# A change to a kernel

A Trainium2 kernel in Tile. Each change is traced through the code before it is run; then its result is given, and at the end why.

## The inputs

From the reference program:

~~~python
D_MODEL = 1024
BATCH = 1
SEQ = 256
DEPTH = 2
DEC_BATCH = 1
DEC_SEQ = 1024
PAST_LEN = 256
GRID_W = 64
N_EVEN = (DEPTH + 1) // 2
N_ODD = DEPTH // 2
EPS = 1e-6
ROPE_BASE = 10000.0
NEG_INF = -1e30
Q_BLOCK = 128
A_HEADS = 16
A_KV_HEADS = 4
A_HEAD_DIM = 64
A_WIDTH = A_HEADS * A_HEAD_DIM
A_KV_WIDTH = A_KV_HEADS * A_HEAD_DIM
WINDOW = 128
BLOCK = 128
B_HEADS = 4
B_HEAD_DIM = 256
B_WIDTH = B_HEADS * B_HEAD_DIM
B_CHUNK = 64
B_CONV = 3
C_HEADS = 16
C_NOPE = 64
C_ROPE = 32
C_VDIM = 64
C_Q_RANK = 384
C_KV_RANK = 256
C_WIDTH = C_HEADS * C_VDIM
AB_SIZES = [A_WIDTH, A_KV_WIDTH, A_KV_WIDTH, A_WIDTH, B_WIDTH, B_WIDTH, B_WIDTH, B_WIDTH, B_WIDTH, 4 * B_HEADS]
AB_IN = sum(AB_SIZES)
AB_SPLITS = [sum(AB_SIZES[:i + 1]) for i in range(len(AB_SIZES) - 1)]
C_SIZES = [C_Q_RANK, C_KV_RANK, C_ROPE, C_WIDTH]
C_IN = sum(C_SIZES)
C_SPLITS = [sum(C_SIZES[:i + 1]) for i in range(len(C_SIZES) - 1)]
kernel_name = "hybrid_dit_swa_mlstm_mla_step"
F32 = jnp.float32
~~~

The reference program's inputs, by name, type and shape:

~~~text
x_prompt: float32 [1, 256, 1024]
x_sample: float32 [1, 1024, 1024]
cache_a_k: float32 [1, 1, 256, 4, 64]
cache_a_v: float32 [1, 1, 256, 4, 64]
state_b_mem: float32 [1, 1, 2, 4, 256, 256]
state_b_norm: float32 [1, 1, 2, 4, 256]
state_b_max: float32 [1, 1, 2, 4]
cache_c_kv: float32 [1, 1, 256, 256]
cache_c_krope: float32 [1, 1, 256, 32]
c: float32 [1, 1024]
c_ctx: float32 [1024]
norm_g: float32 [2, 1024]
w_mod: float32 [2, 1024, 3072]
b_mod: float32 [2, 3072]
w_in_ab: float32 [1, 1024, 7696]
sink_a: float32 [1, 16]
conv_b: float32 [1, 3, 2048]
gate_bias_b: float32 [1, 16]
norm_b: float32 [1, 1024]
w_out_ab: float32 [1, 2048, 1024]
w_in_c: float32 [1, 1024, 1696]
q_norm_c: float32 [1, 384]
w_qb_c: float32 [1, 384, 1536]
kv_norm_c: float32 [1, 256]
w_kvb_c: float32 [1, 256, 2048]
w_out_c: float32 [1, 1024, 1024]
final_norm: float32 [1024]
~~~

## The kernel

This version passes the check below. Parts that the changes do not touch are left out, as marked.

~~~python
import itertools
from contextlib import ExitStack
from functools import partial
import numpy as np
import concourse.bass as bass
import concourse.tile as tile
from concourse import mybir
F32 = mybir.dt.float32
F32R = mybir.dt.float32r
BF16 = mybir.dt.bfloat16
AF = mybir.ActivationFunctionType
ALU = mybir.AluOpType
# ... lines 13 to 15 left out
D = 1024
TS = 1024
TP = 256
T = TS + TP
PAST = 256
NT = T // 128
KD = D // 128
# ... lines 23 to 28 left out
def _rope_tables(n_tok, width, grid_w=64, base=10000.0):
    half = width // 4
    f32 = np.float32
    freqs = np.power(f32(base), -(np.arange(half, dtype=f32) / f32(half))).astype(f32)
# ... lines 33 to 36 left out
    for ax in range(2):
        ang = (pos[ax][None, :] * freqs[:, None]).astype(f32)
        c, s = np.cos(ang), np.sin(ang)
        r = ax * 2 * half
        cos[r:r + half] = c
        cos[r + half:r + 2 * half] = c
        sin[r:r + half] = -s
        sin[r + half:r + 2 * half] = s
    reps = 128 // width
    return np.tile(cos, (reps, 1)), np.tile(sin, (reps, 1))
def _constants():
# ... lines 48 to 57 left out
    rst = np.ones((128, T), f32)
# ... lines 59 to 66 left out
class Kern:
# ... lines 68 to 74 left out
    def later(self, f, n=1):
        if self.flow:
            self.flow.later(f, n)
        else:
            f()
# ... lines 80 to 89 left out
    def t(self, pool, shape, dt, tag, bufs=None):
        return pool.tile(shape, dt, tag=tag, name=self.nm(tag), **({"bufs": bufs} if bufs else {}))
    def set_psum(self, **banks):
        for p in getattr(self, "psum", {}).values():
            p.release()
# ... lines 95 to 104 left out
    def psT(self):
        return self.bank("T")
# ... lines 107 to 113 left out
def body(tc, I, O, dbg=None, stop_at=None):
    K = Kern(tc, I, O, dbg)
    with ExitStack() as ctx:
        K.const = ctx.enter_context(tc.tile_pool(name="const", bufs=1))
        K.dram = ctx.enter_context(tc.tile_pool(name="dram", bufs=1, space=DRAM))
        K.left = lambda n: tc.alloc_tile_pool(name=n, bufs=1, side="left", reuse_waits="tile")
        K.right = lambda n: tc.alloc_tile_pool(name=n, bufs=1, side="right", reuse_waits="tile")
        K.set_psum(S=6, T=2)
# ... lines 122 to 125 left out
def pipelined(gens, ahead):
    waiting = []
    for g in gens:
        for use in g:
            waiting.append(use)
            if len(waiting) > ahead:
                waiting.pop(0)()
            yield
    for use in waiting:
        use()
class Flow:
    def __init__(self):
        self.now, self.due = 0, {}
    def later(self, f, n):
        self.due.setdefault(self.now + n, []).append(f)
# ... lines 141 to 143 left out
    def drain(self):
        while self.due:
# ... lines 146 to 151 left out
    K.small = small
    K.ident = small[:, 0, :]
    K.mbf = c.tile([128, 3, 128], BF16, tag="mbf", name="mbf")
# ... lines 155 to 159 left out
    K.vpad = unit[:, 1:5].rearrange("p (a e) -> p a e", a=2)
    K.sel = [unit[:, 1:3], unit[:, 0:2]]
    K.mhalf = c.tile([128, 1], F32, tag="mhalf", name="mhalf")
    nc.vector.memset(K.mhalf, -0.5)
def setup_cond(K, sp):
    nc, c = K.nc, K.const
    K.condT = c.tile([128, 16], F32, tag="condT", name="condT")
# ... lines 167 to 177 left out
    K.gcol = c.tile([128, 16], F32, tag="gcol", name="gcol")
# ... lines 179 to 182 left out
    K.dma(brow, K.I["b_mod"][0, 0:2 * D].rearrange("(k p) -> k p", p=128))
    K.bcol = sp.tile([128, 16], F32, tag="bcol", name="bcol")
# ... lines 185 to 188 left out
    K.modd = [K.t(K.dram, [2, 3 * D], F32, f"modd{l}") for l in range(2)]
    K.A = [None, None]
    K.Bm = [None, None]
def mod_load(K, pool, k):
    ws = []
    for i in range(2):
        w = K.t(pool, [128, KD, 128], F32, "wm", 4)
        f = slice(i * D + k * 128, i * D + (k + 1) * 128)
        K.dma(w, K.I["w_mod"][0, :, f].rearrange("(k p) f -> p k f", p=128))
        ws.append(w)
    return ws
def mod_start(K, pool, k, ws):
    nc, l, c = K.nc, 0, K.const
    if k == 0:
        K.A[l], K.Bm[l] = [c.tile([128, 2, 8], F32, tag=f"{n}{l}", name=f"{n}{l}") for n in "AB"]
# ... lines 204 to 207 left out
    rows = K.t(pool, [2, 256], F32, "mrow", 3)
    nc.scalar.mul(rows, ps[0:2, 0:256], 0.5)
    def columns():
        pc = K.ps()
        for i in range(2):
            K.tr(pc[:, 2 * i:2 * i + 2], rows[:, i * 128:(i + 1) * 128])
        nc.vector.tensor_scalar(K.Bm[l][:, :, k], pc[:, 0:2], K.bcol[:, k:k + 1], None, ALU.add)
        nc.vector.tensor_scalar(K.A[l][:, :, k], pc[:, 2:4], K.bcol[:, 8 + k:9 + k], K.gcol[:, k:k + 1],
                                ALU.add, ALU.mult)
    return columns
def mod_ab(K, l, mv):
    nc, c = K.nc, K.const
    A = c.tile([128, 2, 8], F32, tag=f"A{l}", name=f"A{l}")
    B = c.tile([128, 2, 8], F32, tag=f"B{l}", name=f"B{l}")
    for cd in range(2):
        nc.vector.tensor_copy(B[:, cd, :], mv[:, cd, 0, :])
        nc.vector.scalar_tensor_tensor(A[:, cd, :], mv[:, cd, 1, :], 1.0, K.gcol[:, l * 8:(l + 1) * 8],
                                       ALU.add, ALU.mult)
    K.A[l], K.Bm[l] = A, B
def mod_steps(K, p, blocks, ahead, width=512):
# ... lines 228 to 230 left out
    def ask():
        if parts:
# ... lines 233 to 235 left out
            asked.append(w)
# ... lines 237 to 246 left out
    late = None
    for l, f in blocks:
        acc = K.t(p, [128, 2, width], F32, "macc", 2)
        for k in range(KD):
# ... lines 251 to 258 left out
            if late and k == 5:
                late()
                late = None
            yield
        late = partial(total, l, f, acc)
    if late:
        late()
class DenseBlock:
    def __init__(self, K, wp, cols, fn, bufs, width, src="w_in_ab"):
        self.K, self.wp, self.cols, self.fn, self.bufs, self.width = K, wp, cols, fn, bufs, width
        self.src, self.w, self.wf, self.when, self.asked = K.I[src][0], [], [], [], 0
        self.parts = 2
    def ask(self):
        K, F, a = self.K, sum(n for _, n in self.cols), 2 * self.asked
        wf = K.t(self.wp, [128, 2, self.width], F32, "wf", 2)[:, :, 0:F]
        o = 0
        for c0, n in self.cols:
            K.dma(wf[:, :, o:o + n], self.src[a * 128:(a + 2) * 128, c0:c0 + n].rearrange("(k p) f -> p k f", p=128))
            o += n
        self.asked += 1
        self.wf.append(wf)
    def split(self):
        K, F, wf = self.K, sum(n for _, n in self.cols), self.wf.pop(0)
        for k in range(2):
            wh, wl = [K.t(self.wp, [128, self.width], F32R, n, int(2 * self.bufs))[:, 0:F] for n in ("wh", "wl")]
            K.nc.scalar.copy(wh, wf[:, k])
            K.nc.gpsimd.tensor_sub(wl, wf[:, k], wh.bitcast(F32))
            self.w.append((wh, wl))
    def load(self):
        while len(self.w) < KD:
            if self.asked < KD // 2 and len(self.wf) < 2:
                self.ask()
            else:
                self.split()
    def run(self):
        units = self.fn(self.w)
        if self.K.pairs:
            for half in range(2):
                for u in units[0:2]:
                    u.products(half, 2)
                    yield u.cost / 2
            units = units[2:]
        for u in units:
            n = u.cost * (1 if self.K.pairs else self.parts)
            for i in range(n):
                u.products(i, n)
                yield u.cost / n
class Unit:
    def __init__(self, K, w, fs, F, h, l, done, across):
        self.K, self.w, self.fs, self.F, self.h, self.l, self.done, self.across = K, w, fs, F, h, l, done, across
        self.n = F if across else h.shape[2]
        self.cost = 2 if self.n == 512 else 1
    def products(self, part, n):
        K = self.K
        if not part:
            self.ps = K.ps()
        for k in range(part * KD // n, (part + 1) * KD // n):
# ... lines 316 to 319 left out
        if part == n - 1:
# ... lines 321 to 328 left out
def weave(main, n, side, total, lag=0):
    spent = 0
    for i in range(n):
        next(main, None)
        while spent * n < (i + 1 - lag) * total:
            spent += next(side, total)
    for _ in side:
        pass
class Dense:
# ... lines 338 to 342 left out
    def stream(self, n, step=0):
        for _ in range(n):
            b = self.blocks.pop(0)
            b.load()
            if self.blocks:
                self.blocks[0].load()
            for cost in b.run():
                self.t += cost if step else 0
                while step and self.t >= step:
                    next(self.mods, None)
                    self.t -= step
                yield cost
    def units(self, n):
        for _ in range(n):
            b = self.blocks.pop(0)
            b.load()
            yield from b.run()
    def pump(self, now):
# ... lines 361 to 363 left out
        if b.asked < KD // 2 and len(b.wf) < 2:
            b.ask()
            b.when.append(now + 3)
        if b.wf and len(b.w) < 2 * b.bufs - KD and now >= b.when[0]:
            b.when.pop(0)
            b.split()
def mod_cols(K, l, sp):
    nc = K.nc
    rows = K.t(sp, [32, 128], F32, "modrow", 1)
    for a in range(2):
        K.dma(rows[a * 16:(a + 1) * 16, :], K.modd[l][a, 0:2 * D].rearrange("(k p) -> k p", p=128))
    ps = K.psT()
    K.tr(ps[:, 0:32], rows)
# ... lines 377 to 379 left out
def gate_rows(K, p, l):
    return [gate_row(K, p, l, cd, f"gate{cd}") for cd in range(2)]
def gate_row(K, p, l, cd, tag="gate"):
    t = K.t(p, [128, D], F32, tag, 1)
    K.dma(t, K.modd[l][cd:cd + 1, 2 * D:3 * D].to_broadcast([128, D]))
# ... lines 385 to 392 left out
def hT_chunk(K, l, ci, xs_tiles, tmp_pool):
# ... lines 394 to 396 left out
    A, B = K.A[l], K.Bm[l]
    for k in range(KD):
# ... lines 399 to 402 left out
        nc.vector.tensor_scalar(t[:, 0:N], ps[:, 0:N], A[:, cd, k:k + 1], B[:, cd, k:k + 1], ALU.mult, ALU.add)
# ... lines 404 to 407 left out
def xT_tile(K, x, xT):
    for a in range(0, KD, 4):
# ... lines 410 to 412 left out
        dst, src = xT[:, a:a + 4, :], ps.rearrange("p (k t) -> p k t", k=4)
        if a:
            K.nc.vector.tensor_copy(dst, src)
        else:
            K.nc.scalar.copy(dst, src)
def xT_mod(K, l, ci, k, t):
# ... lines 419 to 421 left out
    nc.vector.tensor_scalar(t, t, K.A[l][:, cd, k:k + 1], K.Bm[l][:, cd, k:k + 1], ALU.mult, ALU.add)
    nc.scalar.copy(hh, t)
    (nc.gpsimd if (k + ci) % 2 else nc.vector).tensor_sub(hl, t, hh.bitcast(F32))
def norm_x(K, pool, x, bufs=5):
    nc = K.nc
    xs = K.t(pool, [128, D], F32, "xs", bufs)
    ss = K.t(pool, [128, 1], F32, "xss", 4)
    nc.scalar.activation(xs, x, AF.Square, accum_out=ss)
    r = rstd_of(K, pool, ss, D, EPS, "xr")
    nc.vector.tensor_scalar(xs, x, r[:, 0:1], None, ALU.mult)
    return xs
def x_src(K, tt):
    if tt < 8:
        return K.I["x_sample"][0, tt * 128:(tt + 1) * 128, :]
    return K.I["x_prompt"][0, (tt - 8) * 128:(tt - 7) * 128, :]
# ... lines 437 to 440 left out
def rope(K, pool, ps, P, tok0, N, tab, rot, eng=None):
# ... lines 442 to 449 left out
def split_out(K, pool, src, P, N, scale, dh, dl, eng=None):
# ... lines 451 to 462 left out
def rope_split(K, pool, ps, t0, N, scale, dh, dl):
# ... lines 464 to 471 left out
    def add():
        nc.vector.tensor_add(t, t, s)
        split = partial(split_to, K, pool, t, 128, N, scale, dh, dl)
        K.later(split) if K.spread else split()
    K.later(first) if K.spread else first()
def split_to(K, pool, src, P, N, scale, dh, dl, l=None):
# ... lines 478 to 491 left out
def vsplit_out(K, pool, src, ng, dst):
# ... lines 493 to 497 left out
    K.dma(dst, t)
def silu2_out(K, pool, ps, N, dst, tag="sz_th"):
# ... lines 500 to 502 left out
    def gate():
        nc.vector.scalar_tensor_tensor(th, th, 1.0, ps[:, 0:N], ALU.add, ALU.mult)
        K.later(lambda: K.dma(dst, th if len(dst.shape) == 2 else th.rearrange("p (c t) -> p c t", t=128)))
    K.later(gate) if K.spread else gate()
def layer_ab(K):
    nc, I = K.nc, K.I
    left, right = K.left, K.right
# ... lines 510 to 513 left out
    d["qh"], d["ql"] = [[dram([256, T], F32R, f"q{s}{g}") for g in range(4)] for s in "hl"]
    d["sza"] = [dram([256, T], F32, f"sza{g}") for g in range(4)]
    d["aT"] = [dram([KD, 128, 128], F32, f"aT{t}") for t in range(NT)]
    d["bT"] = [dram([KD, 128, 128], F32, f"bT{t}") for t in range(NT)]
# ... lines 518 to 521 left out
    hp = right("hT0")
    K.hTh, K.hTl = [], []
    for ci, (t0, N) in enumerate(CHUNKS):
        K.hTh.append(hp.tile([128, KD, N], F32R, tag=f"hh{ci}", name=f"hTh{ci}"))
        K.hTl.append(hp.tile([128, KD, N], F32R, tag=f"hl{ci}", name=f"hTl{ci}"))
    wp = K.wp = right("w0")
    sp = left("start")
    setup_cond(K, sp)
    def load_x(tt):
        x = K.t(sp, [128, D], F32, "xin", 6)
        K.dma(x, x_src(K, tt))
        ss = K.t(sp, [128, 1], F32, "xss", 4)
        jk = K.t(sp, [128, D], BF16, "xjk", 1)
        nc.scalar.activation(jk, x, AF.Square, accum_out=ss)
        r = rstd_of(K, sp, ss, D, EPS, "xr")
# ... lines 537 to 539 left out
    mods = [(0, 2 * D + f) for f in range(0, D, 512)] + [(1, f) for f in range(0, 2 * D, 512)]
    blocks = [DenseBlock(K, wp, [(O_VA, 256), (O_G, 16)], partial(a_values, K, gt), 6, 272)]
    dense = Dense(blocks)
    xT = [sp.tile([128, KD, N], F32, tag=f"xT{ci}", name=f"xT{ci}") for ci, (_, N) in enumerate(CHUNKS)]
    done, ready, late = [], [], []
    def start_x(tt):
        x = load_x(tt)
        ci, i = chunk_of(tt)
        def rest():
            xT_tile(K, x, xT[ci][:, :, i * 128:(i + 1) * 128])
            if i == CHUNKS[ci][1] // 128 - 1:
                ready.append(ci)
# ... lines 552 to 554 left out
    def start_mod(k):
        ws = mod_load(K, sp, k)
        fin = mod_start(K, sp, k, ws)
        def rest():
            fin()
            done.append(k)
            for ci in ready:
# ... lines 562 to 564 left out
    for n, a in enumerate("mxmxmxmxmxmxmxmxxx"):
        late.append(start_x(next(xs)) if a == "x" else start_mod(next(ks)))
        if n == 12:
            blocks[0].load()
        if len(late) > 2:
            late.pop(0)()
    for f in late:
        f()
    sp.release()
    gp = left("gates")
    tp = right("scr")
    K.ring = tp
    K.cvp = right("conv")
    for h in range(4):
        blocks += b_proj(K, wp, tp, h)
    blocks.append(DenseBlock(K, wp, [(O_KA, 256)], partial(a_keys, K), 6, 272))
    qs, zs = zip(*[a_proj(K, wp, g) for g in range(4)])
    blocks += [qs[0], zs[0], qs[1], zs[1], qs[2], qs[3], zs[2], zs[3]]
    zs[3].parts = 4
    mp = left("mod")
    dense.mods = mod_steps(K, mp, mods[0:2], 4)
    K.tp = gtp = left("gtmp")
    dense.run(1, 1)
    weave(gates(K, gp, gtp, gt), 5, dense.stream(1, 1), 10)
    for _ in dense.mods:
        pass
    gtp.release()
    mp.release()
    mp = left("mod1")
    dense.mods = mod_steps(K, mp, mods[2:], 4)
    dense.run(3, 0.9)
    for _ in dense.mods:
        pass
    mod_cols(K, 1, mp)
    mp.release()
    K.tp = tp
    K.y1 = [K.t(K.dram, [128, D], F32, f"y1_{t}") for t in range(NT)]
    K.y2 = [K.t(K.dram, [128, D], F32, f"y2_{t}") for t in range(NT)]
# ... lines 603 to 622 stand in the diff
    with K.tc.manual_schedule():
        K.pairs = True
        beside_memory(K, bp, dense, 23, 230)
        K.pairs, K.spread = False, True
# ... lines 627 to 638 stand in the diff
    p = left("wo2")
    wt = load_wout(K, p, w, range(2, 8))
    for _ in steps:
        pass
    while opened:
        opened.pop().release()
    hp = K.hp1 = right("hT1")
    K.hTh, K.hTl = [], []
    for ci, (t0, N) in enumerate(CHUNKS):
        K.hTh.append(hp.tile([128, KD, N], F32R, tag=f"hh{ci}", name=f"h1Th{ci}"))
        K.hTl.append(hp.tile([128, KD, N], F32R, tag=f"hl{ci}", name=f"h1Tl{ci}"))
    wp = K.w1 = right("w1")
    sp = right("cst")
    K.cblocks = c_blocks(K)
    K.cblocks[0].load()
    xst = []
    for tt in range(NT):
        if tt in (0, 8):
            gate = gate_row(K, p, 0, tt // 8)
        y = out_tile(K, p, [(d["aT"][tt], 2, 5), (d["aT"][tt], 5, 8)], wt, gate, K.y1[tt], 3)
        K.dma(K.y2[tt], y)
        xst.append(norm_x(K, sp, y, 4))
        ci, i = chunk_of(tt)
        if i == CHUNKS[ci][1] // 128 - 1:
            hT_chunk(K, 1, ci, xst, sp)
            xst = []
    sp.release()
    p.release()
def place_wout(K, p, src, wt, stage, halves, lag):
    def split(w, wf):
        wh, wl = w
        K.nc.scalar.copy(wh, wf)
        K.nc.gpsimd.tensor_sub(wl, wf, wh.bitcast(F32))
    for i, row, half in halves:
        if i == len(wt):
            ci, j = divmod(i, 4)
            if not j:
# ... lines 676 to 682 stand in the diff
def load_wout(K, p, src, ks, given=()):
    nc = K.nc
    K.wbufs = 2 * (len(ks) - len(given)) + (1 if len(ks) == 6 else 2)
    out = []
    def split(i, wf, half=None):
        wh, wl, wf = [t if half is None else t[:, half * 512:half * 512 + 512] for t in (*out[i], wf)]
        nc.scalar.copy(wh, wf)
        (nc.gpsimd if K.flow or i % 3 else nc.vector).tensor_sub(wl, wf, wh.bitcast(F32))
    def begin(i, wf):
        out.append(given[i] if i < len(given) else [K.t(p, [128, D], F32R, "w", K.wbufs) for _ in range(2)])
        if K.flow:
            split(i, wf, 0)
            K.later(partial(split, i, wf, 1))
        else:
            split(i, wf)
    for i, k in enumerate(ks):
        wf = K.t(p, [128, D], F32, "w", K.wbufs)
        def ask(i=i, k=k, wf=wf):
            K.dma(wf, src[k * 128:(k + 1) * 128, :])
            K.later(partial(begin, i, wf), 4)
        K.later(ask, 1 + 3 * i)
    return out
def out_tile(K, p, srcs, wt, gate, res, nk, each=None, xb=1, fast=False):
    nc = K.nc
    x = K.t(p, [128, D], F32, "o_x", xb)
    K.dma(x, res)
    y = K.t(p, [128, D], F32, "w", K.wbufs)
    parts = []
    for src in srcs:
        n = sum(src[i + 2] - src[i + 1] for i in range(0, len(src), 3))
        a = K.t(p, [128, nk, 128], F32, "o_a", 2)[:, 0:n, :]
# ... lines 714 to 718 left out
        ah = K.t(p, [128, nk, 128], F32R, "o_ah", 2)[:, 0:n, :]
        al = K.t(p, [128, nk, 128], F32R, "o_al", 2)[:, 0:n, :]
# ... lines 721 to 724 left out
    for n in range(2):
        sl = slice(n * 512, (n + 1) * 512)
        ps = K.ps()
        for i, ((ah, al), (wh, wl)) in enumerate(zip(parts, wt)):
# ... lines 729 to 731 left out
        nc.vector.tensor_mul(y[:, sl], ps, gate[:, sl])
# ... lines 733 to 736 left out
def a_values(K, gt, wt):
# ... lines 738 to 750 left out
    return [unit_N(K, wt, 272, tt, partial(done, tt)) for tt in range(NT)]
def a_keys(K, wt):
# ... lines 753 to 787 left out
    return [unit_T(K, wt, j * 128, ci, partial(done, j, ci)) for j in range(2) for ci in range(3)]
def a_sinks(K, ap):
    nc = K.nc
    K.sink = ap.tile([128, 16], F32, tag="sink", name="sink")
    K.dma(K.sink, K.I["sink_a"].to_broadcast([128, 16]))
def a_proj(K, wp, g):
    d = K.d
    def plain(ps, N, dh, dl):
        split_to(K, K.tp, ps, 128, N, None, dh, dl, l=K.sc(K.tp, [128, 512], F32R, "so_l"))
    def q_done(ci, j, ps):
        t0, N = CHUNKS[ci]
        dst = [d[s][g][j * 128:(j + 1) * 128, t0:t0 + N] for s in ("qh", "ql")]
        K.later(partial(rope_split, K, K.tp, ps, t0, N, None, *dst) if ci < 2 else partial(plain, ps, N, *dst))
# ... lines 801 to 803 left out
    def units(done):
        return lambda wt: [unit_T(K, wt, j * 128, ci, partial(done, ci, j)) for ci in range(3) for j in range(2)]
    q, z = units(q_done), units(z_done)
    return [DenseBlock(K, wp, [(o + g * 256, 256)], f, 6, 272) for o, f in ((O_QA, q), (O_ZA, z))]
class Attention:
    ORDER = (0, 1, 2, 8, 3, 4, 5, 9, 6, 7)
    LEAD = 12
    def __init__(self, K, ap):
        self.K, self.ap = K, ap
        self.kk = [ap.tile([128, 1792], F32R, tag=f"att_k{s}", name=f"att_k{s}") for s in "hl"]
        self.V = ap.tile([128, 14, 128], F32R, tag="att_v", name="att_v")
        self.G = [Group(self, g, b) for g in range(4) for b in self.ORDER]
# ... lines 816 to 822 left out
        self.end = t
# ... lines 824 to 829 left out
        at = lambda tick, f: self.ask.setdefault(tick, []).append(f)
        for n, G in enumerate(self.G):
            at(self.G[n - 1].s0 if n else 0, G.load)
            at(G.t1 - 3, G.load_gate)
        last = lambda g, bs, f: max([f(G) + 1 for G in self.G if G.g == g and G.b in bs], default=0)
        for g in range(4):
            for n, (part, bs, gone) in enumerate((("a", range(5), 1), ("c", range(8), 2), ("b", range(3, 8), 1),
                                                  ("p", (8, 9), 1))):
                at(last(g - gone, bs, lambda G: G.s0 + 3) or 3 * n // 2, partial(self.load_k, g, part))
                at(last(g - gone, bs, lambda G: G.t1 + 2) or 3 + 3 * n // 2, partial(self.load_v, g, part))
    def span(self, g, part):
        return {"a": (0, 0, 4), "b": (4, 4, 4), "c": (8, 8 + 2 * (g % 2), 2), "p": (10, 12, 2)}[part]
    def load_k(self, g, part):
        src, dst, n = [128 * x for x in self.span(g, part)]
        r = (g % 2) * 64
        for t, nm in zip(self.kk, ("kh", "kl")):
            for half in range(2):
                self.K.dma(t[half * 64:half * 64 + 64, dst:dst + n], self.K.d[nm][g // 2][r:r + 64, src:src + n])
    def load_v(self, g, part):
        src, dst, n = self.span(g, part)
        self.K.dma(self.V[:, dst:dst + n, :], self.K.d["vhl"][src:src + n, :, g, :].rearrange("i p d -> p i d"))
    def run(self, pump, extra):
        K, flow = self.K, self.K.flow
        for i in range(self.end + 5):
# ... lines 854 to 864 left out
            if i in self.use:
                G, k = self.use[i]
                G.turn(k)
                G.split(k)
# ... lines 869 to 886 left out
class Group:
    def __init__(self, A, g, b):
        self.A, self.g, self.b = A, g, b
# ... lines 890 to 899 left out
        self.P, self.D = {}, {}
    def load(self):
        K, d, g, b = self.A.K, self.A.K.d, self.g, self.b
        self.q = K.t(self.A.ap, [128, 4, 128], F32R, "att_q", 2)
        for half, nm in enumerate(("qh", "ql")):
            K.dma(self.q[half * 64:half * 64 + 64], d[nm][g][:, b * 128:(b + 1) * 128].rearrange("(h d) t -> d h t", d=64))
    def load_gate(self):
        K, d, g, b = self.A.K, self.A.K.d, self.g, self.b
        self.sz = K.t(self.A.ap, [128, 2, 128], F32, "att_z", 2)
        K.dma(self.sz, d["sza"][g][:, b * 128:(b + 1) * 128].rearrange("(j p) t -> p j t", p=128))
    def scores(self, h):
        K, (kh, kl), b, off, c0 = self.A.K, self.A.kk, self.b, self.off, self.c0
        S = self.D[h] = K.t(K.psum["D"], [128, 1024], F32, "D")
# ... lines 913 to 922 left out
    def peak(self, h):
        K, ap, S = self.A.K, self.A.ap, self.D[h]
# ... lines 925 to 931 left out
    def exp(self, h):
        P, nm, den = self.P[h // 2]
        i = slice(h % 2, h % 2 + 1)
        self.A.K.nc.scalar.activation(P[:, h % 2, 0:self.w + 1], self.D[h][:, self.off:769], AF.Exp,
                                      bias=nm[:, i], accum_out=den[:, i])
    def normal(self, pr):
        P, _, den = self.P[pr]
        nc = self.A.K.nc
        nc.vector.reciprocal(den, den)
        for i in range(2):
            pv = P[:, i, 0:self.w]
            nc.gpsimd.tensor_scalar(pv, pv, den[:, i:i + 1], 1.0, ALU.mult, ALU.mult)
    def turn(self, k):
        K, o = self.A.K, k * 128
        self.T = K.bank("mm")
        for h in range(4):
            K.tr(self.T[:, h * 128:(h + 1) * 128], self.P[h // 2][0][:, h % 2, o:o + 128])
    def split(self, k):
        K, ap = self.A.K, self.A.ap
        ph, pl = [K.t(ap, [128, 512], F32R, n, 2) for n in ("att_ph", "att_pl")]
        K.nc.scalar.copy(ph, self.T)
        K.nc.vector.tensor_sub(pl, self.T, ph.bitcast(F32))
        self.D[k, "p"] = ph, pl
    def weighted(self, k):
        K, kb = self.A.K, self.kbs[k]
        if k == 0:
            self.av = K.psV()
        ph, pl = self.D[k, "p"]
        K.mm(self.av, self.A.V[:, kb, :], ph, k == 0, False)
        K.mm(self.av, self.A.V[:, kb, :], pl, False, k == len(self.kbs) - 1)
    def out(self):
        K, nc, sz = self.A.K, self.A.K.nc, self.sz
        v = self.av.rearrange("p (j r t) -> p j r t", j=2, r=2)
        o = K.t(self.A.ap, [128, 2, 128], F32, "att_o", 2)
        nc.scalar.mul(o[0:64], v[64:128, :, 0, :], 0.5)
        nc.scalar.mul(o[64:128], v[0:64, :, 1, :], 0.5)
        nc.vector.scalar_tensor_tensor(o[0:64], v[0:64, :, 0, :], 0.5, o[0:64], ALU.mult, ALU.add)
        nc.vector.scalar_tensor_tensor(o[64:128], v[64:128, :, 1, :], 0.5, o[64:128], ALU.mult, ALU.add)
        def gated():
# ... lines 971 to 1002 stand in the diff
                m = src[x + 2] - src[x + 1]
                K.dma(a[:, o:o + m, :], src[x][src[x + 1]:src[x + 2]].rearrange("k p t -> p k t"))
# ... lines 1005 to 1035 stand in the diff
        for n, k in [(n, k) for n in range(2) for k in range(2 * nk)]:
            if not k:
                ps[n] = K.ps()
            sl = slice(n * 512, (n + 1) * 512)
            (ah, al), (wh, wl) = T[i]["s"][k // nk], wt[k]
            h, l = ah[:, k % nk, :], al[:, k % nk, :]
            K.mm(ps[n], h, wh[:, sl], k == 0, False)
            K.mm(ps[n], h, wl[:, sl], False, False)
            K.mm(ps[n], l, wh[:, sl], False, k == 2 * nk - 1)
            if n and k % nk == nk - 1:
                K.later(partial(split, i + 1, k // nk))
            if k == 2 * nk - 1:
                K.later(partial(taken, i, n, ps[n]))
            yield
def gates(K, pp, gp, gt):
    nc, I = K.nc, K.I
    cw = gp.tile([48, 128], F32, tag="cwr", name="cwr")
    K.dma(cw, I["conv_b"][0].rearrange("j (k p) -> (j k) p", p=128))
    K.cw = pp.tile([128, 3, 16], F32, tag="cw", name="cw")
    ps = K.psT()
    K.tr(ps[:, 0:48], cw)
    pv = ps[:, 0:48].rearrange("p (j k) -> p j k", j=3)
    nc.vector.tensor_scalar(K.cw[:, :, 0:8], pv[:, :, 0:8], 0.5, None, ALU.mult)
    nc.vector.tensor_scalar(K.cw[:, :, 8:16], pv[:, :, 8:16], 1.0 / 32, None, ALU.mult)
    nb = gp.tile([8, 128], F32, tag="nbr", name="nbr")
    K.dma(nb, I["norm_b"].rearrange("a (k p) -> (a k) p", p=128))
    K.nb = pp.tile([128, 8], F32, tag="nb", name="nb")
    ps = K.psT()
    K.tr(ps[:, 0:8], nb)
    nc.vector.tensor_scalar(K.nb, ps[:, 0:8], 0.5, None, ALU.mult)
    n0 = gp.tile([16, 128], F32, tag="n0r", name="n0r")
    K.dma(n0, I["state_b_norm"][0, 0].rearrange("d h (j p) -> (d h j) p", p=128))
    K.n0 = pp.tile([128, 2, 4, 2, 2], F32, tag="n0", name="n0")
    K.n1 = pp.tile([128, 2, 4, 2], F32, tag="n1", name="n1")
# ... lines 1070 to 1106 left out
    LI = gp.tile([36, T], F32, tag="LI", name="LI")
    LF = gp.tile([36, T], F32, tag="LF", name="LF")
    for src, dst in ((GI, LI), (GF, LF)):
        yield
        for c0, n in ((0, 4), (4, 4), (8, 2)):
# ... lines 1112 to 1114 left out
            nc.scalar.copy(dst[:, c0 * 128:(c0 + n) * 128], ps[0:36, 0:n * 128])
    rst = gp.tile([36, T], F32, tag="rst", name="rst")
# ... lines 1117 to 1121 left out
    B = gp.tile([36, T], F32, tag="gB", name="gB")
    M = gp.tile([36, T], F32, tag="gM", name="gM")
# ... lines 1124 to 1128 left out
    for lo, hi, ini in ((0, TS, True), (TS, T, False)):
        for rows, rev in ((f, False), (b, True)):
            v = [X[rows, lo:hi] for X in (M, LF, LI)]
            if rev:
                v = [X[:, ::-1] for X in v]
            nc.vector.tensor_tensor_scan(v[0], v[1], v[2], m0[rows, :] if ini else 0.0, ALU.add, ALU.max)
    O = K.O["new_state_b_max"]
    K.dma(O[0, 0, 0:1, :].rearrange("a h -> h a"), M[f, T - 1:T])
# ... lines 1137 to 1177 left out
    K.w0 = pp.tile([128, 2, 4, NT], F32, tag="w0b", name="w0b")
# ... lines 1179 to 1181 left out
    yield
    K.cols = []
    for nm, src in (("cv", v), ("cws", ws), ("cem", M)):
# ... lines 1185 to 1189 left out
        K.cols.append(col)
def b_proj(K, wp, tp, h):
    nc, d = K.nc, K.d
    def qk_block(qk, wt):
        pre = [[], []]
        return [unit_T(K, wt, j * 128, ci, lambda ps, ci=ci, j=j: K.later(partial(taken, pre[j], ps, ci, qk, j)))
                for j in range(2) for ci in range(3)]
    def taken(pre, ps, ci, qk, j):
        N = CHUNKS[ci][1]
        p = K.sc(tp, [128, 516], F32, "cpre")
        pre.append(p)
# ... lines 1201 to 1227 left out
    def by_token(f):
        return lambda wt: [unit_N(K, wt, 256, tt, lambda ps, tt=tt: K.later(partial(f, ps, tt))) for tt in range(NT)]
# ... lines 1230 to 1239 left out
    def z_block(wt):
        if h == 3:
            K.cvp.release()
# ... lines 1243 to 1250 left out
        return [unit_T(K, wt, j * 128, ci, partial(done, ci, j)) for ci in range(3) for j in range(2)]
    return [DenseBlock(K, wp, [(o + h * 256, 256)], f, 6, 272) for o, f in
            ((O_QB, partial(qk_block, 0)), (O_KB, partial(qk_block, 1)), (O_VB, by_token(v_split)), (O_OB, by_token(o_tanh)), (O_ZB, z_block))]
class Visit:
    STEPS = ((-7, "load"), (-6, "load_keys"), (-5, "load_scores"), (-5, "load_state"), (-4, "load_other"),
# ... lines 1256 to 1258 left out
             (1, "update"), (6, "gated"), (-3, "decay"), (-2, "decay_split"), (-2, "state_split"), (-1, "split"),
             (1, "normal"), (2, "mixed"), (3, "rms"), (4, "scaled"))
    def __init__(self, K, bp, h, st, kept, c, dr, sample, first, last, other, turn=False):
        self.K, self.bp, self.h, self.st, self.kept = K, bp, h, st, kept
# ... lines 1263 to 1268 left out
    def load(self):
        K, d, h, c, dr = self.K, self.K.d, self.h, self.c, self.dr
        bc = lambda x, n: x.unsqueeze(0).to_broadcast([128, n, 128])
        if self.other or not self.turn:
            self.X = K.t(self.bp, [128, 1028], F32R, "in", 4)
            a = 0 if self.other else 256
            K.dma(self.X[:, a:], d["in"][h][c][:, a:])
            if self.turn:
                self.kept[c] = self
        if self.other:
            self.um = K.t(self.bp, [128, 2, 128], F32, "um", 3)
            K.dma(self.um, bc(d["g"][h, c, dr, 0:2], 2))
        if not self.zero:
            self.wi = K.t(self.bp, [128, 1, 128], F32, "wi", 3)
            K.dma(self.wi, bc(d["g"][h, c, dr, 2:3], 1))
    def part(self, o):
        return self.K.d["st"][self.h][self.c][:, o:o + 256]
    def load_keys(self):
        if not self.other and not self.turn and self.renew:
            self.km = self.K.t(self.bp, [128, 256], F32, "km", 3)
            self.K.dma(self.km, self.part(0))
# ... lines 1290 to 1294 left out
        K, I, h, dr = self.K, self.K.I, self.h, self.dr
# ... lines 1296 to 1299 left out
    def load_other(self):
        if not self.other and not self.turn:
            self.ho = self.K.t(self.bp, [128, 256], F32, "ho", 3)
            self.K.dma(self.ho, self.part(256))
    def load_gate(self):
        if not self.other:
            self.tho = self.K.t(self.bp, [128, 256], F32, "tho", 3)
            self.K.dma(self.tho, self.part(512))
    def load_silu(self):
        if not self.other:
            self.sz = self.K.t(self.bp, [128, 256], F32, "sz", 3)
            self.K.dma(self.sz, self.part(768))
    def masked(self):
        K, nc = self.K, self.K.nc
# ... lines 1314 to 1318 left out
        K, nc = self.K, self.K.nc
# ... lines 1320 to 1335 left out
        K, nc, c, um = self.K, self.K.nc, self.c, self.um
# ... lines 1337 to 1355 left out
    def split(self):
        K, nc = self.K, self.K.nc
# ... lines 1358 to 1370 left out
        K = self.K
# ... lines 1372 to 1391 left out
        K, nc, c = self.K, self.K.nc, self.c
# ... lines 1393 to 1403 left out
        K, nc, out = self.K, self.K.nc, self.H
# ... lines 1405 to 1440 left out
    def keep_keys(self):
        if self.other and not self.turn and self.keyed:
            self.K.dma(self.part(0), self.km)
# ... lines 1444 to 1446 left out
    def keep_out(self):
        if self.other and not self.turn:
            self.K.dma(self.part(256), self.ho)
# ... lines 1450 to 1454 left out
    def store(self):
        if not self.other:
            self.K.dma(self.K.d["bT"][self.c][2 * self.h:2 * self.h + 2].rearrange("j p t -> p j t"),
# ... lines 1458 to 1471 left out
def beside_memory(K, bp, dense, n, total):
    vs = [v for h in range(4) for v in visits(K, bp, h)]
    flow = K.flow
    units, spent = dense.units(n), 0
    lead = -min(o for o, _ in Visit.STEPS)
    slots = lead + 2 * len(vs) + max(o for o, _ in Visit.STEPS)
    for s in range(slots):
        flow.now = s
        for o, name in Visit.STEPS:
            i, odd = divmod(s - lead - o, 2)
# ... lines 1482 to 1484 left out
        while spent * slots < (s + 1) * total:
            spent += next(units, total)
        dense.pump(s)
# ... lines 1488 to 1494 left out
def c_blocks(K):
    d = K.dc = {}
    dram = lambda shape, dt, n: K.t(K.dram, shape, dt, n)
    d["qr"] = [[dram([128, T], F32R, f"cqr{s}{j}") for j in range(4)] for s in range(2)]
    d["kr"] = [dram([32, 1536], F32R, f"ckr{s}") for s in range(2)]
    d["sz"] = [dram([128, T], F32, f"csz{j}") for j in range(8)]
    d["aT"] = [dram([KD, 128, 256], F32, f"caT{c}") for c in range(5)]
    def z_block(z, wt):
# ... lines 1503 to 1505 left out
        return [unit_T(K, wt, j * 128, ci, partial(done, ci, j)) for ci in range(3) for j in range(2)]
    def u_block(b, wt):
        return [unit_N(K, wt, (384, 288)[b], tt, partial(latent, K, b, tt)) for tt in range(NT)]
# ... lines 1509 to 1511 left out
def latent(K, b, tt, ps):
# ... lines 1513 to 1522 left out
    if b and tt >= 8:
        rows = slice((tt - 8) * 128, (tt - 7) * 128)
        K.dma(K.O["new_cache_c_krope"][0, 0, rows, :], u[:, 256:288])
        cko = K.t(p, [128, 256], F32, "cko", 1)
        nc.vector.tensor_mul(cko, u[:, 0:256], K.kvb)
        K.dma(K.O["new_cache_c_kv"][0, 0, rows, :], cko)
# ... lines 1529 to 1537 left out
def kv_latent(K, ci, dst):
    t0, N = CHUNKS[ci] if ci < 3 else (0, 256)
    c, o = ((0, 0), (1, 0), (2, 256), (2, 0))[ci]
    for k in range(2):
# ... lines 1542 to 1545 left out
        split_sb(K, pt[:, 0:N], *[t[c][:, k, o:o + N] for t in dst], scale=None if ci == 3 else K.ncol[:, 3 + k:4 + k])
# ... lines 1547 to 1555 left out
        split_to(K, K.cu2, ps, P, N, None, dh, dl, l=K.t(K.cu2, [128, 512], F32, "rp_t", 2))
# ... lines 1557 to 1567 left out
def split_sb(K, src, h, l, scale=None):
# ... lines 1569 to 1575 left out
def layer_c(K):
    nc, I, d = K.nc, K.I, K.dc
    left, right = K.left, K.right
    lq = left("latq")
    whole = [K.t(lq, [128, 3, T], F32R, "cq", 2) for _ in range(2)]
    cq = K.cq = [[t[:, :, o:o + n] for o, n in CHUNKS] for t in whole]
    cu = left("cu")
    K.szp = right("szp")
# ... lines 1584 to 1587 left out
    K.kvb = cu.tile([128, 256], F32, tag="kvb", name="kvb")
    K.dma(K.kvb, I["kv_norm_c"].to_broadcast([128, 256]))
    K.rtab = cu.tile([128, 2, TS], F32, tag="rtabc", name="rtabc")
    K.cc = cu.tile([128, 2, 288], F32, tag="cc", name="cc")
    dense = Dense(K.cblocks)
# ... lines 1593 to 1595 left out
    dense.run(1)
# ... lines 1597 to 1601 left out
    dense.mods = mod_steps(K, cm, [(1, 2 * D + f) for f in range(0, D, 256)], 4, 256)
    dense.run(3, 0.8)
    for _ in dense.mods:
        pass
    cm.release()
    K.szp.release()
    p = K.cu2 = left("cu2")
# ... lines 1609 to 1616 left out
    K.u = {}
    K.behind = {(0, 5): [partial(q_latent, K, 0)], (0, 9): [partial(q_latent, K, 1)], (1, 1): [partial(q_latent, K, 2)]}
    for n in range(8):
        K.behind[1, n + 2] = [partial(q_rope, K, wr, n % 4, n // 4)]
    K.behind[1, 5].append(partial(k_rope, K, 0))
    K.behind[1, 9].append(partial(k_rope, K, 1))
    dense.run(2)
    K.w1.release()
    K.hp1.release()
# ... lines 1626 to 1637 left out
    p.release()
    cu.release()
    ap = C.ap = left("catt")
# ... lines 1641 to 1649 left out
    K.set_psum(S=3, T=3, V=1, mm=1)
# ... lines 1651 to 1653 left out
    def start_fin():
        for pool in (sets[1], sets[0], wp, lp):
            pool.release()
        p = fin["p"] = right("fin")
        more = [K.t(lq, [128, 3, D], F32R, "cq", 2) for _ in range(2)]
        fin["w"] = load_wout(K, p, I["w_out_c"][0], range(KD), [[t[:, k, :] for t in more] for k in range(3)])
        fin["fn"] = p.tile([128, D], F32, tag="fn", name="fn")
        K.dma(fin["fn"], I["final_norm"].unsqueeze(0).to_broadcast([128, D]))
    def out(tt):
        p = fin["p"]
        if tt in (0, 8):
            fin["gate"] = gate_row(K, p, 1, tt // 8)
        src = d["aT"][tt // 2][:, :, (tt % 2) * 128:(tt % 2) * 128 + 128]
        dst = K.O["y_sample"][0, tt * 128:(tt + 1) * 128] if tt < 8 else K.O["y_prompt"][0, (tt - 8) * 128:(tt - 7) * 128]
# ... lines 1668 to 1670 left out
        y = out_tile(K, p, [(src, 0, 4), (src, 4, 8)], fin["w"], fin["gate"], K.y2[tt], 4, square, fast=tt == NT - 1)
        nc.vector.tensor_add(ss[:, 2:3], ss[:, 0:1], ss[:, 1:2])
        r = rstd_of(K, p, ss[:, 2:3], D, EPS, "fr")
        for n in range(0, D, 512):
            sl = slice(n, n + 512)
            nc.vector.scalar_tensor_tensor(y[:, sl], y[:, sl], r[:, 0:1], fin["fn"][:, sl], ALU.mult, ALU.mult)
            K.dma(dst[:, sl], y[:, sl])
# ... lines 1678 to 1680 left out
    K.ps = K.psS
    for tt in range(4, NT):
        out(tt)
    fin["p"].release()
    ap.release()
    lq.release()
class Mla:
    SLOTS = ((3, 4, 5), (0, 1, 2), (3, 5, 0), (4, 6, 1), (0, 2, 4), (3, 5, 1), (4, 6, 3), (0, 2, 1))
    def __init__(self, K, wp, cq, ckv):
        self.K, self.wp, self.cq, self.ckv = K, wp, cq, ckv
# ... lines 1691 to 1693 left out
    def add_set(self, pool):
        K, kr, n = self.K, self.K.dc["kr"], len(self.KV)
# ... lines 1696 to 1701 left out
        self.KV.append(keys)
    def add_values(self, *pools):
        n = 0
        tiles = []
        for pool, k in zip(pools, (3, 4)):
# ... lines 1707 to 1709 left out
    def add_queries(self, pool):
        K = self.K
        for c, (_, N) in enumerate(CHUNKS):
# ... lines 1713 to 1716 left out
            self.Q.append(t)
    def weights(self, p):
        K, wp, nc = self.K, self.wp, self.K.nc
# ... lines 1720 to 1731 left out
        K, wp, nc = self.K, self.wp, self.K.nc
# ... lines 1733 to 1741 left out
    def spread(self, ps, dst, cols):
        for par in range(2):
            r = slice(par * 64, par * 64 + 64)
            split_sb(self.K, ps[r], *[t[r, cols] for t in dst[par]])
    def keys(self, p, c):
        ps = self.K.ps()
        products(self.K, ps, self.w[p][1], [t[c] for t in self.ckv], 2)
        self.spread(ps, self.KV[p % 2], slice(c * 512, (c + 1) * 512))
    def values(self, q, c, i):
        K = self.K
# ... lines 1752 to 1760 left out
        K, (t0, N) = self.K, CHUNKS[ci]
# ... lines 1762 to 1778 left out
    def pair(self, p, fill):
        n = 0
        for _ in self.scores(p):
            self.ahead += 1
            if self.ahead > 6 and self.use_step():
                next(self.use)
            while fill and fill[0][0] <= n:
                fill.pop(0)[1]()
            n += 1
    def finish(self):
        while self.use_step():
            next(self.use)
        self.tail()
    def use_step(self):
        if next(self.use) == "empty":
# ... lines 1794 to 1796 left out
    def scores(self, p):
        K, nc, ap, keys = self.K, self.K.nc, self.ap, self.KV[p % 2]
        for t0, par in ((t0, par) for t0 in range(0, T, 256) for par in range(2)):
            sample = t0 < TS
            ci = t0 // 512
            rows = slice(0, 128 if par else 96)
            Q, KK = [t[rows] for t in self.Q[ci][par]], [t[rows] for t in keys[par]]
# ... lines 1804 to 1806 left out
            def part(bank, bo, b, k0, n):
# ... lines 1808 to 1814 left out
            def finish(b):
                st = K.t(ap, [128, 8], F32, "cst", 4)
                nm, wt, dw, rd = st[:, 0:1], st[:, 1:4], st[:, 4:7], st[:, 7:8]
                if sample:
                    nc.vector.tensor_reduce(nm, mx[:, b, :], AX.X, ALU.min)
                    nc.scalar.activation(wt, mx[:, b, :], AF.Exp, bias=nm, scale=-1.0)
# ... lines 1821 to 1864 left out
    def uses(self):
        K, nc = self.K, self.K.nc
        pending = None
        o = sz = None
        while True:
# ... lines 1870 to 1878 left out
            kb0, nk = (0, 10) if t0 < TS else (10, 2)
# ... lines 1880 to 1916 left out
def kernel(**inputs):
# ... lines 1918 to 1926 left out
    for n, shape in _OUTS:
        O[n] = nc.dram_tensor(f"out_{n}", shape, F32, kind="ExternalOutput").ap()
# ... lines 1929 to 1932 left out
~~~

## The check

Each version is built for the chip and then run in the instruction-level simulator with its race detector on. The run must end, and the outputs must be finite and agree with the reference within bounds. A version can fail by a data race, a semaphore race, a deadlock, NaN or inf, wrong values, a read of memory that it has not written, or a refusal by the build. The simulator fills memory that was never written with NaN and refuses most reads of bytes that still belong to an earlier tile. Tile gives a tile its slot at its first write; tiles of one tag take their slots in the order in which the code first writes them, while other ready work may be reordered; a deadlock over slots is found when the kernel is built. The race detector takes semaphore waits and drains, with what follows from them, as order. Queue order serves between TensorE's matmuls and transposes, except in the row-tile case below; on another engine it does not order a compute instruction's write after an earlier compute instruction's read, whatever the distance. It also counts as data races, when nothing orders them, two engines on one PSUM bank and 32-partition quadrant, reads included; two matmuls from different row tiles of one tiling mode into one bank and quadrant; and two Pool instructions in which different Q7 cores both read or both write the same 16 partitions, the cores being counted from each operand's start partition. A wait on an engine's compute instruction covers its earlier compute instructions. Most reads of SBUF or PSUM bytes last written under another tensor's name are refused, padding included.

## Change 1, to the kernel above

~~~diff
--- before.py
+++ after.py
@@ -603,20 +603,21 @@
     w = I["w_out_ab"][0]
     opened = [hp]
     wt, rows = [], [8, 9, 10, 11, 12, 13, 14, 15, 0, 1]
+    gate, pools = {}, []
+    steps = out_steps(K, pools, Attention.ORDER, wt, lambda tt: gate[0 if tt < 8 else 1], lambda tt: x_src(K, tt),
+                      lambda tt: ((d["bT"][tt], 0, 5), (d["bT"][tt], 5, 8, d["aT"][tt], 0, 2)), lambda tt: K.y1[tt])
     def release():
         for pool in (stage, tp, wp):
             pool.release()
         K.ring = None
         p = right("wo1")
         opened.append(p)
-        gate = {}
+        pools.append(p)
         def late():
             gate[0], gate[1] = gate_rows(K, p, 0)
         K.later(late, 8)
-        steps = out_steps(K, p, Attention.ORDER, wt, lambda tt: gate[0 if tt < 8 else 1], lambda tt: x_src(K, tt),
-                          lambda tt: ((d["bT"][tt], 0, 5), (d["bT"][tt], 5, 8, d["aT"][tt], 0, 2)), lambda tt: K.y1[tt])
         next(steps)
-        return steps, place_wout(K, hp, w, wt, p, [(i, rows[i], half) for half in range(2) for i in range(6, 10)], 4)
+        return place_wout(K, hp, w, wt, p, [(i, rows[i], half) for half in range(2) for i in range(6, 10)], 4)
     K.set_psum(S=3, mm=3, T=2)
     bp = left("mls")
     K.flow = Flow()
@@ -627,12 +628,13 @@
         bp.release()
         gp.release()
         K.set_psum(D=2, mm=3, V=1)
-        ap = left("att")
-        a_sinks(K, ap)
         K.rpool.release()
         stage = right("raw")
-        steps = beside_attention(K, ap, dense, place_wout(K, hp, w, wt, stage, [(i, rows[i], half) for i in range(6)
-                                                                                  for half in range(2)], 3), release)
+        ap = left("att")
+        pools.append(ap)
+        a_sinks(K, ap)
+        beside_attention(K, ap, dense, steps, place_wout(K, hp, w, wt, stage, [(i, rows[i], half) for i in range(6)
+                                                                               for half in range(2)], 3), release)
     K.flow = None
     ap.release()
     K.set_psum(S=5, T=3)
@@ -676,7 +678,7 @@
                 new = [K.t(p, [128, KD * CHUNKS[ci][1] // D, D], F32R, f"h{s}{ci}") for s in "hl"]
                 wt += [[t[:, m, :] for t in new] for m in range(KD * CHUNKS[ci][1] // D)]
         sl = slice(half * 512, half * 512 + 512)
-        wf = K.t(stage, [128, 512], F32, "wraw", 4)
+        wf = K.t(stage, [128, 512], F32, "wraw", lag - 1 if lag < 4 else lag)
         K.dma(wf, src[row * 128:(row + 1) * 128, sl])
         K.later(partial(split, [t[:, sl] for t in wt[i]], wf), lag)
         yield
@@ -971,32 +973,34 @@
             nc.gpsimd.tensor_mul(o, o, sz)
             K.later(lambda: K.dma(K.d["aT"][self.b][2 * self.g:2 * self.g + 2].rearrange("j p t -> p j t"), o))
         K.later(gated)
-def beside_attention(K, ap, dense, place, release):
+def beside_attention(K, ap, dense, steps, place, release):
     A = Attention(K, ap)
-    units, spent, steps, left = dense.units(2), 0, None, 160
+    units, spent, left = dense.units(2), 0, 160
     lead = A.LEAD + 1
     n = lead + 42
     asks = [*range(lead + 17, lead + 41, 2), *range(lead + 43, lead + 47), *range(lead + 48, lead + 56, 2)]
     def extra(i):
-        nonlocal spent, steps, left, place
+        nonlocal spent, left, place
         while spent < 20 and spent < max(3, (i + 1) * 10 / lead if i < lead else 10 + (i + 1 - lead) / 4):
             spent += next(units, 20)
+        if i == n - 6:
+            next(steps)
         if i == n:
-            steps, place = release()
+            place = release()
         if i in asks:
             next(place)
-        while i > n + 5 and left > 160 * (A.end - i) / (A.end - n - 5):
+        while i >= n - 1 and left > max(160 * (A.end - i) / (A.end - n + 1), 155 if i < n + 4 else 0):
             next(steps)
             left -= 1
     A.run(dense.pump, extra)
     K.flow.drain()
-    return steps
-def out_steps(K, p, tts, wt, gate, res, srcs, dst, nk=5):
+def out_steps(K, pools, tts, wt, gate, res, srcs, dst, nk=5):
     nc, tts = K.nc, list(tts)
     T = [dict(tt=tt, a={}, s={}) for tt in tts]
     def load(i, part):
         if i < len(T):
-            a = T[i]["a"][part] = K.t(p, [128, nk, 128], F32, "o_a", 2)
+            a = T[i]["a"][part] = K.t(pools[0], [128, nk, 128], F32, "o_a0", 1) if i + part == 0 else \
+                K.t(pools[1], [128, nk, 128], F32, "o_a", 2)
             o = 0
             src = srcs(T[i]["tt"])[part]
             for x in range(0, len(src), 3):
@@ -1005,31 +1009,34 @@
                 o += m
     def load_res(i):
         if i < len(T):
-            T[i]["x"] = K.t(p, [128, D], F32, "o_x", 1)
+            T[i]["x"] = K.t(pools[1], [128, D], F32, "o_x", 1)
             K.dma(T[i]["x"], res(T[i]["tt"]))
     def split(i, part):
         if i < len(T):
-            T[i]["s"][part] = [K.t(p, [128, nk, 128], F32R, n, 2) for n in ("o_ah", "o_al")]
+            T[i]["s"][part] = [K.t(pools[0], [128, nk, 128], F32R, n + "0", 1) if i + part == 0 else
+                               K.t(pools[1], [128, nk, 128], F32R, n, 2) for n in ("o_ah", "o_al")]
             half(i, part, 0)
     def half(i, part, n):
         ks = slice(n * (nk // 2), nk if n else nk // 2)
         a, (ah, al) = T[i]["a"][part][:, ks], [t[:, ks] for t in T[i]["s"][part]]
         nc.scalar.copy(ah, a)
         nc.gpsimd.tensor_sub(al, a, ah.bitcast(F32))
-        K.later(lambda: load(i + 1, part) if n else half(i, part, 1))
+        K.later(lambda: half(i, part, 1) if not n else load(i + 1, part) if i + part else None)
     def taken(i, n, ps):
         t, sl = T[i], slice(n * 512, (n + 1) * 512)
         if n == 0:
-            t["y"] = K.t(p, [128, D], F32, "o_y", 2)
+            t["y"] = K.t(pools[1], [128, D], F32, "o_y", 2)
         nc.vector.tensor_mul(t["y"][:, sl], ps, gate(t["tt"])[:, sl])
         nc.gpsimd.tensor_add(t["y"][:, sl], t["y"][:, sl], t["x"][:, sl])
         if n:
             K.later(lambda: (load_res(i + 1), K.dma(dst(t["tt"]), t["y"])))
     load(0, 0)
+    K.later(partial(split, 0, 0), 3)
+    yield
     load(0, 1)
-    K.later(partial(split, 0, 0), 3)
-    K.later(partial(split, 0, 1), 5)
-    K.later(partial(load_res, 0), 7)
+    load(1, 0)
+    K.later(partial(split, 0, 1), 3)
+    K.later(partial(load_res, 0), 5)
     yield
     for i in range(len(T)):
         ps = [None, None]
~~~

### Trace

1. The diff, hunk by hunk.
 - layer_ab, first part: `steps` is built before the manual schedule, with a list `pools` and a shared `gate` dict. `release()` appends `wo1` to `pools`, calls `next(steps)` and returns only the second `place_wout` (lag 4).
 - layer_ab, second part: `rpool` is released and `raw` opened before `att`; `ap` is appended to `pools`.
 - `place_wout`: `wraw` gets `lag - 1` slots at lag 3 and stays at 4 for lag 4.
 - `beside_attention`: a `next(steps)` at `i == n - 6`; the matmul loop starts at `n - 1` where it used to start at `n + 6`; the threshold changes.
 - `out_steps`: the first piece uses tags `o_a0`, `o_ah0`, `o_al0` (one slot each) in `pools[0]`, the rest use `pools[1]`; there is now an extra yield, `load(1, 0)` moves up, and the delays shrink.

2. Do the pool names resolve? A generator body runs at the first `next`, so `pools[0]` is read at `n - 6`, after `pools.append(ap)`. `pools[1]` is read first at `i == n`, in `release()`, after `pools.append(p)`. Index 0 is `att` and index 1 is `wo1`. Both names hold.

3. Is `load` complete for every piece? (0,0) loads at the first `next`; (0,1) and (1,0) at the second. When `half(0,0,1)` ends, `i + part` is 0, so nothing is loaded again. `half(0,1,1)` loads (1,1), `half(1,0,1)` loads (2,0), and so on. No piece is missed or loaded twice.

4. Is the DRAM source written? (0,0) reads `bT[0]` blocks 0 to 4, stored beside the memory phase, which ended earlier. (0,1) reads `aT[0]` rows 0:2, written by group g=0, b=0, the first group. `n = lead + 42` lies well after it. These reads follow their writes.

5. `wraw` with three slots: the asks in the first series are two ticks apart and the split comes 3 ticks later, so at most two are in flight. `wo1` tags with lag 4 and asks one tick apart need four or so, and keep four. For operand legality: the copies run on ScalarE and the subtractions on GpSimd, all in SBUF. Growth in `att` is 3 × 5 × 128 × 4 = 7680 bytes per partition. The full totals cannot be formed from the printed lines.

6. Timing of the loop. `lead = 13`, `n = 55`. `A.end` comes from left-out lines. It can be bounded: sample key blocks are the neighbours plus two past blocks (5 for the middle six, 4 at the edges), and prompt blocks have 2. That gives 30 + 8 + 4 = 42 uses per g, or 168 in all. At one use per tick, end is about 181 and the denominator `A.end - n + 1` about 127. `ORDER` puts a short prompt group after three long ones (4+5+5+2 = 16 uses against 16 scores), which fits uses running without padding.

7. Loop by hand, denominator 127, left starting at 160.
 - i=n-1: threshold 160, no step.
 - i=n: threshold 158.7, two steps (k=0,1), left 158.
 - n+1: 157.5, k=2. n+2: 156.2, k=3. n+3: cap 155, k=4, left 155.
 - n+4: 153.7, two steps, k=5 and k=6, left 153.
 - n+5: 152.4, k=7. n+6: 151.2, k=8. n+7: 149.9, k=9 and then n=1, k=0.

8. Are the activations split in time? `split(0,0)` is set for n-3 and its second half for n-2; k=0..4 start at n. `split(0,1)` is set for n+3 and covers blocks 0,1; blocks 2..4 come at n+4. k=5 and 6 (blocks 0,1) run at n+4 and k=7 (block 2) at n+5. All are written first.

9. Is the gate there? `late` is queued at i=n for n+8. `taken(0, 0)` is queued at n+7 for n+8, behind `late` in that tick's list. `load_res` runs at n+5. This is tight but ordered.

10. Are the weights there? `K.mm(ps[n], h, wh[:, sl], ...)` reads `wt[k]`. The first series covers i=0..5; its last ask is lead+39, and with lag 3 it is written at lead+42 = n. k=0..5 are fine.
 The second series is `(i, rows[i], half) for half in range(2) for i in range(6, 10)` with lag 4, and its asks start at lead+43 = n+1. So half 0 of wt[6] is asked at n+1 and split by `K.later(partial(split, ...), lag)` at n+5. wt[7], wt[8], wt[9] follow at n+6, n+7, n+8.
 Step 7 traces k=6 at n+4, k=7 at n+5, k=8 at n+6 and k=9 at n+7. Each matmul is issued one tick before the copy that fills its weights.

11. Does anything else write wt[6] earlier? `new` creates a four-part tile at i=4; ask i=4 writes m=0, i=5 writes m=1, and wt[6] is m=2. Nothing touches m=2 before the lag-4 split. The tile took its slot at wt[4]'s first write, so its m=2 part is still bytes last written under `hTh1`/`hTl1`. Dependencies follow traced order, so a later write cannot become a producer for an earlier read; it only waits as write-after-read.

12. How sensitive is this to the hidden `A.end`? k=6 falls at n+4 when 6·d/160 < 5, that is d < 133.3. k=9 falls before n+8 when d < 142.2, so end < 197. Half 1 of wt[9] is asked at lead+54 and split at n+16; its matmul is the 20th step, at n+15 for d=127. Only prompt groups padded to four ticks (46 per g, end about 197) would make the times merely coincide. The cap `155 if i < n + 4` binds only for d ≤ 128, which supports d near 127. The old loop began at n+6 and reached k=6 at about n+10, after n+5, so the moved start removed this distance.

13. Weighing. The first fault met is the matmul with k=6, n=0 on the first output tile, reading a part of `wt[6]` that has not been written under its name. It does not depend on engine timing, only on the hidden `A.end` being near 181. The forecast is a refused read of another tile's bytes. The remaining doubt is the left-out schedule lines.

Verdict before the run: it reads memory that it has not written, or goes out of bounds (chance of passing: 27 in 100).

### Result

The version read memory that it had not written, or went out of bounds.

~~~text
RuntimeError: Attempt to read data for sbuf tensor hh1_3205_15155 (id: 2524) accessed memory that's potentially conflicting with
  - hTh1_131 (line 525, 
~~~

## Trying a fix

Step 10 found it: hh1 is the four-part tile for wt[4] to wt[7], read while its bytes still belong to hTh1 (line 525); the message is cut there. Its pace also reaches wt[9] half 1 before n+16. Pacing must follow both halves; earlier asks would crowd wraw.

~~~diff
--- before.py
+++ after.py
@@ -990,5 +990,5 @@
         if i in asks:
             next(place)
-        while i >= n - 1 and left > max(160 * (A.end - i) / (A.end - n + 1), 155 if i < n + 4 else 0):
+        while i >= n - 1 and left > max(160 * (A.end - i) / (A.end - n + 1), 155 * min(1, (A.end - i) / (A.end - n - 7))):
             next(steps)
             left -= 1
~~~

Five early steps remain. With A.end near 181, k=6 to 9 of half 0 come at n+8 to n+11, after splits at n+5 to n+8; half 1 of wt[9] comes at n+18, after n+16. The later rate, about 1.30 steps per tick, stays below the old 1.32. No tile is added. One mm bank is held longer, and the unprinted space totals and tick order could still hide a second fault. Chance of passing: 77 in 100.

The patched version passed the check.

The pass fits the order that the forecast counts, with `A.end` near 181 taken from a reconstruction; the patched version was not run on a chip. The patch cures the fault and keeps the five early steps, but gives up later overlap, since k=6 could come at n+6. "earlier asks would crowd wraw" is too broad: half 1 asks at n+6, n+7, n+9 and n+10 keep at most four in flight. No run tested the half 1 distance alone.

## Why change 1 failed

The rule comes from the code and the message: a part of a tile must be written, in traced order, before it is read. Tile can order a write traced later only behind the read. In the kernel before the change, `while i > n + 5` put k=6 at about n+10, after its split. A chip would be harmed too: the matmul would take old activation bytes as weights and give a wrong first tile, with nothing later to correct it (not run).

The trace in hindsight. The forecast was right, and by the right cause: step 10 decided it, and step 11 named `hTh1`, which the message confirms.

Step 5 is false: "`wraw` with three slots". At lag 3, `lag - 1 if lag < 4 else lag` gives two; asks two ticks apart with a split after three still fit two.

Step 12 is slightly off: "binds only for d ≤ 128". At n+3 the threshold falls below 155 only for d < 128; at 128 it equals 155.

Steps 6, 7 and 12 rest on a reconstructed `A.end`; the results are consistent with it but do not print it. Step 12's second early read, `wt[9]` half 1 at n+15 against n+16, was not reached; by the same reconstruction the patched version moves that read to n+18.

To carry over. When a consumer loop is moved earlier in a tick-driven schedule, tabulate for each step the tick that reads each weight part against the ask tick plus the lag that writes it, for both halves, before trusting the pacing formula.
